# A change to a kernel

A Trainium2 kernel in raw Bass. Each change is traced through the code before it is run; then its result is given, and at the end why.

## The inputs

From the reference program:

~~~python
D_MODEL = 1024
BATCH = 1
SEQ = 1024
DEPTH = 2
HEAD_DIM = 64
N_MIXERS = 2
A_Q_HEADS = 16
A_KV_HEADS = 4
A_HALF_WINDOW = 128
B_GROUPS = ((128, 1), (512, 4), (2048, 16))
B_Q_HEADS = 8
B_KV_HEADS = 2
D_FF = -(-8 * D_MODEL // (3 * 256)) * 256
A_QKV = (A_Q_HEADS + 2 * A_KV_HEADS) * HEAD_DIM
B_QKV = len(B_GROUPS) * (B_Q_HEADS + 2 * B_KV_HEADS) * HEAD_DIM
A_OUT = A_Q_HEADS * HEAD_DIM
B_OUT = B_Q_HEADS * HEAD_DIM
N_A_LAYERS = (DEPTH + 1) // 2
N_B_LAYERS = DEPTH // 2
RMS_EPS = 1e-6
NEG = -1e30
DEPTH_2 = 1
MIX_WIDTH = D_MODEL
SSM_WIDTH = MIX_WIDTH // 2
CONV_WIDTH = MIX_WIDTH - SSM_WIDTH
SSM_GROUP = 16
SSM_N_GROUPS = SSM_WIDTH // SSM_GROUP
SSM_STATE = 64
CONV_HEAD_DIM = 64
CONV_N_HEADS = CONV_WIDTH // CONV_HEAD_DIM
CONV_K = 3
DT_MIN = 0.001
DT_MAX = 0.1
EPS = 1e-6
IN_COLS = 2 * SSM_WIDTH + 4 * CONV_WIDTH
_drawn_inputs = setup_inputs
def setup_inputs(seed=0):
    out = dict(first_inputs(seed))
    for name, value in second_inputs(seed + 1).items():
        if name != "x":
            out[name + "_2"] = value
    return out
def setup_inputs(seed=0):
    import zlib
    import numpy as np
    out = dict(_drawn_inputs(seed))
    spreads = {}
    factors = {'norm_mix': 4.277,
     'a_sink': 62.376,
     'norm_gain_2': 3.372,
     'ssm_a_re_2': 64.0,
     'ssm_a_im_2': 49.672,
     'ssm_log_dt_2': 51.712,
     'ssm_b_re_2': 64.0,
     'ssm_b_im_2': 64.0,
     'ssm_c_re_2': 64.0,
     'ssm_c_im_2': 64.0,
     'ssm_d_2': 3.426,
     'b_glu_2': 200.0,
     'final_norm_gain_2': 23.882}
    for name, (base, spread) in spreads.items():
        noise = np.random.default_rng([zlib.crc32(name.encode()), seed]).standard_normal(out[name].shape)
        drawn = base * np.exp(spread * noise) if base else spread * noise
        out[name] = jnp.asarray(drawn.astype(out[name].dtype))
    for name, factor in factors.items():
        out[name] = (out[name] * factor).astype(out[name].dtype)
    return out
~~~

## The kernel

This version passes the check below. Parts that the changes do not touch are left out, as marked.

~~~python
from contextlib import ExitStack
import concourse.bass as bass
import numpy as np
from concourse import mybir
F32 = mybir.dt.float32
F32R = mybir.dt.float32r
ALU = mybir.AluOpType
ACT = mybir.ActivationFunctionType
P = 128
D = 1024
S = 1024
KC = D // P
ST = S // P
HALF = 512
# ... lines 15 to 21 left out
SW = 512
# ... lines 23 to 28 left out
class Unit:
# ... lines 30 to 45 left out
    def parts(self, n):
        lo, hi = self.window(n)
        shift = 0 if self.pad else self.first // P
        return [(c, n + c + shift) for c in range(self.chunks) if c * P < hi and (c + 1) * P > lo]
# ... lines 50 to 52 left out
    def add(self, name, d, frees=1):
        self.used[d] += 1
        self.of[name] = (d, self.used[d], self.freed[d])
        self.freed[d] += frees
# ... lines 57 to 63 left out
    def add(self, name, s, last, dmas=1):
        self.dmas[s] += dmas
        self.of[name] = (s, self.last[s], 16 * self.dmas[s])
        self.last[s] = last
# ... lines 68 to 71 left out
NF = FF // 256
NORMS = 7
SSM_LOADS = 19
def gate_up_at(g):
    return 0 if g == 0 else 4 + 12 * (g - 1)
def down_at(g):
    return 8 + 12 * g if g < NF - 1 else 4 + 12 * (NF - 1)
def is_up(pos):
    return pos in (2, 3) or pos >= 4 and (pos - 4) % 12 in (2, 3) and pos < down_at(NF - 1)
def freed_at(pos):
    return sum(1 for p in range(pos % 3, pos, 3) if not is_up(p))
TURN = [sum(1 for p in range(4, 28) if p % 3 == d and not is_up(p)) for d in range(3)]
def units():
    a, b = slopes(16), slopes(24)
    out = [Unit(0, j, 0, 1, 3, -P, 0, a[4 * j:4 * j + 4]) for j in range(4)]
    for g, dil in enumerate((1, 4, 16)):
        for j in range(2):
            s = [dil * v for v in b[8 * g + 4 * j:8 * g + 4 * j + 4]]
            wide = dil < 16
            out.append(Unit(1, j, g, dil, 2 if wide else 1, -64 if wide else 0, 64 if wide else 0, s))
# ... lines 92 to 107 stand in the diff
        if u > 0:
            use.add(("ada", 1 + u), 0)
    use.add(("ada", 5), 0)
    for m in range(KC):
        use.add(("wo", 0, m), m % 3)
    use.add(("next ada",), 3)
    norm(1)
    ffn = [len(range(d, 12 * NF, 3)) for d in range(3)]
    ffn_frees = [freed_at(12 * NF + (d - 12 * NF) % 3) for d in range(3)]
    use.block(("ffn", 0), ffn + [5], ffn_frees + [5])
    norm(2)
    for u in range(4, 10):
        for what in ("q0", "q1", "kv", "v"):
            use.add((what, u), 0)
    for g in range(3):
        use.add(("lse", g), g)
    for m in range(4):
        for g in range(3):
            use.add(("alpha", m, g), (3 + 3 * m + g) % 4)
    for m in range(KC):
        use.add(("wo", 1, m), m % 3)
    norm(3)
    use.block(("ffn", 1), ffn + [0], ffn_frees + [0])
    norm(4)
    norm(5)
    for j in range(4):
        for w in range(4):
            use.add(("conv", j, w), w)
        if j == 0:
            use.add(("c^T",), 3)
    for what in ("win", "lag", "z", "u", "u^T"):
        for e in range(4):
            use.add((what, e), e)
    for h in range(2):
        use.add(("w re", h), 2 * h)
        use.add(("w im", h), 2 * h + 1)
    for what in ("y", "y^T", "glu"):
        for e in range(4):
            use.add((what, e), e)
    for m in range(KC):
        use.add(("out", m), m % 3)
    norm(6)
    for t in range(ST):
        use.add(("store", t), t % 3)
    return use.of
def plan_weights():
# ... lines 154 to 173 left out
    for n, (what, last) in enumerate(rest):
        s.add(what, (2 + n) % 3, last)
    return s.of
def two_blocks_kernel(nc, x, c, ada_w, ada_b, norm_mix, norm_ffn, ffn_w_in, ffn_w_out, a_w_in, a_w_out, a_sink,
# ... lines 178 to 183 left out
    with ctx:
        def sb(name, shape, dt=F32):
            return ctx.enter_context(nc.sbuf_tensor(name, shape, dt))
        def sem(name):
            return ctx.enter_context(nc.semaphore(name))
        with ExitStack() as parts:
            def part(name, shape):
                return parts.enter_context(nc.sbuf_tensor(name, shape, F32R))
            hT_high = part("hT_high", [P, KC, S])
# ... lines 193 to 197 left out
            h_low = part("h_low", [P, KC, S])
        hT = sb("hT", [P, KC, S])
# ... lines 200 to 205 left out
        vec = sb("vec", [P, 176])
        cond = sb("cond", [P, KC])
        mod = sb("mod", [P, 2, 48])
        gain = sb("gain", [P, NORMS, KC])
# ... lines 210 to 221 left out
        ADA_B, COND, GAINS, B_GLU, CONV_W = 0, 96, 104, 160, 164
        def places(*sizes):
            at, got = 0, []
            for n in sizes:
                got.append(arena[:, at:at + n])
                at += n
            assert at <= arena_words, (at, arena_words)
            return got
        LAY = []
        for layer, (n_out, width, keys, vals) in enumerate(((8, 384, S, 8), (12, 256, S + P, 9))):
# ... lines 232 to 240 left out
        rows_in = arena[:, 20000:20256].rearrange("p (t f) -> p t f", t=2)
# ... lines 242 to 245 left out
        h_whole = hlow_.rearrange("p (k t) -> p k t", k=KC)
# ... lines 247 to 262 left out
        win = win_.rearrange("p (c r s) -> p c r s", c=NP, r=2)
        zs = zs_.rearrange("p (e t) -> p e t", t=S)
        yT = ph_.rearrange("p (e t) -> p e t", t=S)
        h_flat = hT[:, :, :].rearrange("p k t -> p (k t)")
        u_blk = h_flat[:, 0:4096].rearrange("p (g i h) -> p i g h", g=NG, i=TB)
        uT = h_flat[:, 4096:8192].rearrange("p (g b) -> p g b", g=NG)
        turned = h_flat[:, 0:4096].rearrange("p (r c b) -> p r c b", r=2, c=NP)
        y_blk = h_flat[:, 0:4096].rearrange("p (j f) -> p j f", j=TB)
        s_prev = win_.rearrange("p (r c b) -> p r c b", r=2, c=NP)
        bpow = zs_.rearrange("p (r c i h) -> p r c i h", r=2, c=NP, i=TB)
        by_lag = t_[0:GC, 0:2048].rearrange("p (g j h) -> p g j h", g=NP, j=TB)
        b_raw = lag_[:, 0:512].rearrange("p (r c h) -> p r c h", r=2, c=NP)
        c_raw = lag_[:, 512:1024].rearrange("p (r n s) -> p r n s", r=2, n=2)
        cm_tmp = [lag_[:, 1024 + 768 * i:1024 + 768 * (i + 1)] for i in range(4)]
        small_at = [0]
        def small(n=16):
            small_at[0] += n
            return small_[:, small_at[0] - n:small_at[0]]
        are, aim, ldt, d_in = small(), small(), small(), small(32)
        z_re, z_im, s_cos, s_sin, a_r, a_i = (small() for _ in range(6))
# ... lines 283 to 288 stand in the diff
        cond_ready = sem("cond_ready")
        w_landed = [sem(f"w_landed{s}") for s in range(3)]
        acc_ready = [sem(f"acc_ready{d}") for d in range(4)]
        acc_free = [sem(f"acc_free{d}") for d in range(4)]
        ada_landed = [sem(f"ada_landed{b}") for b in range(5)]
        ada_step = sem("ada_step")
        ada_read = sem("ada_read")
        dve_step = sem("dve_step")
        pool_step = sem("pool_step")
        squares = sem("squares")
        squares_summed = sem("squares_summed")
        dev_ready = sem("dev_ready")
        rstd_ready = sem("rstd_ready")
        scaled = sem("scaled")
        h_ready = sem("h_ready")
        x_ready = sem("x_ready")
        k_ready = sem("k_ready")
        pad_ready = sem("pad_ready")
        bias_ready = sem("bias_ready")
        scores_ready = sem("scores_ready")
# ... lines 309 to 326 left out
        shifted = sem("shifted")
# ... lines 328 to 363 left out
        def as_f32(ap):
            return ap.bitcast(F32)
# ... lines 366 to 372 left out
        def _(sp):
            def into(name):
                s, last, _ = WTS[name]
                if last:
                    d, number = acc_number(last)
                    sp.wait_ge(acc_ready[d], number)
                return wpair[s], w_landed[s]
            def load(name, rows, k):
                w, landed = into(name)
                sp.dma_start(w[:, :].rearrange("p (k n) -> p k n", k=k), rows).then_inc(landed, 16)
            def load_mix(u):
# ... lines 384 to 388 left out
                sp.dma_start(kv[:, :, 0:DH], rows[:, :, ck:ck + DH]).then_inc(landed, 16)
                sp.dma_start(kv[:, :, DH:P], rows[:, :, cv:cv + DH]).then_inc(landed, 16)
            def load_ffn(l):
                lasts, _ = WTS[("ffn", l)]
                used, _ = ACC[("ffn", l)]
                hid_before = 2 * NF * l
                def group(g, s):
                    if s == 2:
                        src, k = wout_rows[l][:, bass.ds(2 * g, 2), :], 2
                    else:
                        src, k = win_rows[l][:, :, bass.ds(256 * g + s * FF, 256)], KC
                    sp.dma_start(wpair[s][:, :].rearrange("p (k n) -> p k n", k=k), src).then_inc(w_landed[s], 16)
                for s in range(2):
                    d, number = acc_number(lasts[s])
                    sp.wait_ge(acc_ready[d], number)
                    group(0, s)
                sp.wait_ge(acc_ready[1], used[1] + 1)
                with sp.Fori(0, NF // 2) as i:
                    for b in range(2):
                        sp.wait_ge(acc_ready[2], 8 * i + (used[2] + 4 * b - 2))
                        group(2 * i + (b + 1), 0)
                        sp.wait_ge(hid_ready, hid_before + 4 * i + (2 * b + 2))
                        group(2 * i + (b + 1), 1)
                        sp.wait_ge(acc_ready[0], used[0] + 8 * i + (2 + 4 * b))
                        group(2 * i + b, 2)
# ... lines 414 to 420 stand in the diff
                at += 8
            for ap in (final_norm, norm_gain_2[0], final_norm_gain_2):
                sp.dma_start(rows_in[at:at + 8, 1, :], ap.rearrange("(m f) -> m f", f=P)).then_inc(small_landed, 16)
                at += 8
# ... lines 425 to 431 stand in the diff
            for n in range(4):
                load(("wo", 0, n), wo_rows[0][:, :, 256 * n:256 * n + 256], KC)
            load_ffn(0)
            for u in range(4, 10):
                load_mix(u)
            for n in range(2):
                load(("wo", 1, n), wo_rows[1][:, :, 512 * n:512 * n + 512], 4)
            load_ffn(1)
            for j in range(4):
                for h, (first, second) in enumerate(((2, 4), (3, 5))):
                    w, landed = into(("conv", j, h))
                    two = w[:, :].rearrange("p (o k n) -> p o k n", o=2, k=KC)
                    for o, part in enumerate((first, second)):
                        at = SW * part + P * j
                        sp.dma_start(two[:, o], in2_rows[:, :, at:at + P]).then_inc(landed, 16)
            for n in range(2):
                load(("z", n), in2_rows[:, :, SW + 256 * n:SW + 256 * n + 256], KC)
            for n in range(2):
                load(("u", n), in2_rows[:, 4 * n:4 * n + 4, 0:SW], 4)
            load(("glu",), glu_rows, 4)
            for n in range(4):
                load(("out", n), out2_rows[:, :, 256 * n:256 * n + 256], KC)
            for t in range(ST):
                sp.wait_ge(acc_free[t % 3], ACC[("store", t)][2] + 1)
                sp.dma_start(out[0, P * t:P * t + P, :], arena[:, 1024 * t:1024 * t + 1024]).then_inc(stored, 16)
            sp.wait_ge(stored, 16 * ST)
        @block.gpsimd
        def _(pool):
            steps = [0]
            def after(ins):
                steps[0] += 1
                ins.then_inc(pool_step, 1)
                pool.wait_ge(pool_step, steps[0])
# ... lines 465 to 510 left out
            pool.wait_ge(acc_free[0], ACC[("ada", 5)][2] + 1)
# ... lines 512 to 544 left out
            for r, (b_ap, c_ap) in enumerate(((ssm_b_re_2, ssm_c_re_2), (ssm_b_im_2, ssm_c_im_2))):
# ... lines 546 to 560 left out
            def square(dst_re, dst_im, re, im):
# ... lines 562 to 564 left out
                nc.gpsimd.tensor_tensor(dst_re, st0, st1, ALU.subtract)
# ... lines 566 to 602 left out
            tt(st0, st0, st1, ALU.subtract)
# ... lines 604 to 616 left out
            def cmul(out_re, out_im, xr, xi, yr, yi, minus=False):
# ... lines 618 to 623 left out
                nc.gpsimd.tensor_tensor(out_re, t[0], t[1], ALU.add if minus else ALU.subtract)
                after(nc.gpsimd.tensor_tensor(out_im, t[3], t[2], ALU.subtract if minus else ALU.add))
# ... lines 626 to 634 left out
            for k in range(7):
                n = 2 ** k
                tr, ti = turn_r[:, 16 * k:16 * k + 16], turn_i[:, 16 * k:16 * k + 16]
                for at in range(0, n, 32):
                    m = min(32, n - at)
                    cmul(phase[:, 0, :, n + at:n + at + m], phase[:, 1, :, n + at:n + at + m],
                         phase[:, 0, :, at:at + m], phase[:, 1, :, at:at + m], turns(tr, m), turns(ti, m))
# ... lines 642 to 649 left out
        def _(pe):
# ... lines 651 to 659 left out
            def dense(dst, chunks, w, src, first=True, last=True):
                for n, k in enumerate(chunks):
# ... lines 662 to 665 left out
            def norm(n):
                dst, ready = take(("norm sum", n))
                pe.wait_ge(squares_summed, (KC - 1) * (n + 1))
                for t in range(ST):
                    mm = nc.tensor.matmul(dst[:, t:t + 1], hT[:, 0, P * t:P * t + P], ones[:, :], start=True, stop=True)
                mm.then_inc(ready, 1)
                dst, ready = take(("norm spread", n))
                pe.wait_ge(rstd_ready, n + 1)
                for t in range(ST):
                    mm = nc.tensor.matmul(dst[:, P * t:P * t + P], rst[:, n, 4, t:t + 1].to_broadcast([P, P]), ident[:, :], start=True, stop=True)
                mm.then_inc(ready, 1)
            def modulation(r, read):
                dst, ready = take(("ada", r))
# ... lines 679 to 684 left out
            def project(u, part):
                lay = LAY[UNITS[u].layer]
                if part < 6:
# ... lines 688 to 693 left out
                    at = P * (part // 2) if part < 4 else 0
                    first = part % 2 == 0
                    if u in (0, 4):
                        pe.wait_ge(h_ready, KC * (2 * UNITS[u].layer) + 4 * (part % 2) + 4)
                    mm = dense(acc[d], range(4 * (part % 2), 4 * (part % 2) + 4), lambda k: w[:, k, at:at + P], lambda k: hT[:, k, :],
# ... lines 699 to 723 left out
            def turn(t):
# ... lines 725 to 729 left out
                for m, (c, _) in enumerate(UNITS[u].parts(n)):
# ... lines 731 to 734 left out
            def outputs(t):
# ... lines 736 to 744 left out
                for m, (_, vt) in enumerate(parts):
# ... lines 746 to 762 left out
            def ffn(l):
                used, freed = ACC[("ffn", l)]
                def at(pos, i):
# ... lines 766 to 768 left out
                def split_products(dst, chunks, high, low, src_high, src_low, wait=None):
                    for n, k in enumerate(chunks):
                        if wait:
                            wait(k)
                        for w, srcs in ((high, (src_high, src_low)), (low, (src_high,))):
                            for m, src in enumerate(srcs):
                                for t in range(2):
                                    mm = nc.tensor.matmul(dst[:, HALF * t:HALF * t + HALF], w(k), src(k)[:, HALF * t:HALF * t + HALF],
                                                          start=n == 0 and w is high and m == 0, stop=k == chunks[-1] and w is low)
                    return mm
                def gate_up(pos, g, i, wait=None):
                    for n, (s, m) in enumerate(((0, 0), (0, 1), (1, 0), (1, 1))):
                        dst, ready = at(pos + n, i)
                        if m == 0:
                            pe.wait_ge(w_split[s], g + (NF * l + 1))
                        low = w_low[s][:, :].rearrange("p (k n) -> p k n", k=KC)
                        high = w_high[:, s].rearrange("p (k n) -> p k n", k=KC)
                        cols = slice(P * m, P * m + P)
                        split_products(dst, range(KC), lambda k: high[:, k, cols], lambda k: low[:, k, cols], lambda k: hT_high[:, k, :],
                                       lambda k: h_low[:, k, :], wait if n == 0 else None).then_inc(ready, 1)
                def down(pos, g, b, i, last=False):
                    pe.wait_ge(w_split[2], g + (NF * l + 1))
                    pe.wait_ge(hid_split, 2 * g + (2 * NF * l + 2))
                    low = w_low[2][:, :].rearrange("p (k n) -> p k n", k=2)
                    high = w_high[:, 2].rearrange("p (k n) -> p k n", k=2)
                    for m in range(KC):
                        if not last and m in (0, 1):
                            pe.wait_ge(hid_ready, 2 * g + (2 * NF * l + 3 + m))
                        dst, ready = at(pos + m, i)
                        cols = slice(P * m, P * m + P)
                        split_products(dst, range(2), lambda k: high[:, k, cols], lambda k: low[:, k, cols], lambda k: hid_high[:, b, k, :],
                                       lambda k: hid_low[:, b, k, :]).then_inc(ready, 1)
                gate_up(0, 0, 0, lambda k: pe.wait_ge(h_ready, KC * (2 * l + 1) + k + 1))
                pe.wait_ge(hid_ready, 2 * NF * l + 2)
                with pe.Fori(0, NF // 2) as i:
                    for b in range(2):
                        gate_up(4 + 12 * b, 2 * i + (1 + b), i)
                        if l == 0 and b == 1:
                            pe.wait_ge(acc_free[3], i + freed[3])
                            pe.wait_ge(ada_read, 8 * i + 36)
                            modulation_sums(acc[3], ada_sum).then_inc(acc_ready[3], 1)
# ... lines 810 to 828 stand in the diff
                dst, ready = take(("wo", 0, m))
                w = weights(("wo", 0, m // 2))[:, :].rearrange("p (k n) -> p k n", k=KC)
                dense(dst, range(KC), lambda k: w[:, k, P * (m % 2):P * (m % 2) + P], lambda k: LAY[0]["oT"][:, k, :]).then_inc(ready, 1)
            dst, ready = take(("next ada",))
            pe.wait_ge(ada_read, 28)
            modulation_sums(dst, ada_sum).then_inc(ready, 1)
            norm(1)
            ffn(0)
            norm(2)
            attention(4, 10)
            pe.wait_ge(lse_ready, 3)
            for g in range(3):
                dst, ready = take(("lse", g))
                for n in range(ST):
                    mm = nc.tensor.transpose(dst[0:8, P * n:P * n + P], lse[:, g, n, :], ident[:, :])
                mm.then_inc(ready, 1)
            for m in range(4):
                for g in range(3):
                    dst, ready = take(("alpha", m, g))
                    pe.wait_ge(share_ready, 1)
# ... lines 849 to 857 left out
            norm(3)
            ffn(1)
            norm(4)
            norm(5)
            pe.wait_ge(h_ready, 40)
            for j in range(4):
                for n in range(4):
                    dst, ready = take(("conv", j, n))
                    w = weights(("conv", j, n // 2))[:, :].rearrange("p (o k n) -> p o k n", o=2, k=KC)
                    dense(dst, range(KC), lambda k: w[:, n % 2, k, :], lambda k: hT[:, k, :]).then_inc(ready, 1)
# ... lines 868 to 875 left out
            for q in range(4):
                dst, ready = take(("win", q))
                for k in range(4):
                    for r in range(2):
                        at = P * (2 * k + r)
                        mm = nc.tensor.transpose(dst[:, at:at + P], bpow[:, r, 4 * q + k, :, :], ident[:, :])
# ... lines 882 to 892 left out
            for e in range(4):
                dst, ready = take(("z", e))
                w = weights(("z", e // 2))[:, :].rearrange("p (k n) -> p k n", k=KC)
                dense(dst, range(KC), lambda k: w[:, k, P * (e % 2):P * (e % 2) + P], lambda k: hT[:, k, :]).then_inc(ready, 1)
            w = [weights(("u", n))[:, :].rearrange("p (k n) -> p k n", k=4) for n in range(2)]
            for d in range(4):
                dst, ready = take(("u", d))
                for i in range(2):
                    for k in range(KC):
                        mm = nc.tensor.matmul(dst[:, HALF * i:HALF * i + HALF], hT[:, k, 2 * d + i::TB], w[k // 4][:, k % 4, :],
# ... lines 903 to 914 left out
            for h in range(2):
                for r, what in enumerate(("w re", "w im")):
# ... lines 917 to 955 left out
            for m in range(KC):
                dst, ready = take(("out", m))
                w2 = weights(("out", m // 2))[:, :].rearrange("p (k n) -> p k n", k=KC)
                at = P * (m % 2)
                if m == 0:
                    pe.wait_ge(conv_ready, 4)
                dense(dst, range(4, 8), lambda k: w2[:, k, at:at + P], lambda k: y_conv[:, k - 4, :], True, False)
                if m == 0:
                    pe.wait_ge(glu_ready, 4)
                dense(dst, range(4), lambda k: w2[:, k, at:at + P], lambda k: y_ssm[:, k, :], False, True).then_inc(ready, 1)
            norm(6)
            pe.wait_ge(h_ready, 48)
            for t in range(ST):
                dst, ready = take(("store", t))
                for k in range(KC):
                    mm = nc.tensor.transpose(dst[:, P * k:P * k + P], hT[:, k, P * t:P * t + P], ident[:, :])
                mm.then_inc(ready, 1)
        @block.scalar
        def _(act):
# ... lines 975 to 978 left out
            def copied(name):
                d, _, freed = ACC[name]
                act.wait_ge(acc_free[d], freed + 1)
            def copy(dst, name, src=None, scale=1.0):
                a = ready(name)
                nc.scalar.activation(dst, a if src is None else src(a), ACT.Copy, scale=scale).then_inc(acc_free[ACC[name][0]], 1)
            def norm(n, wait_chunk):
                for k in range(KC):
                    wait_chunk(k)
                    nc.scalar.activation(hT[:, k, :], xT[:, k, :], ACT.Square).then_inc(squares, 1)
                if n in (1, 3):
                    first_weights(n // 2)
                act.wait_ge(acc_free[3], ACC[("norm sum", n)][2] + 1)
                nc.scalar.activation(dev[:, n, :], var[:, n, :], ACT.Sqrt).then_inc(dev_ready, 1)
                if n < 4:
                    l, at = n // 2, 24 * (n % 2)
                    for k in range(KC):
                        act.wait_ge(scaled, KC * n + k + 1)
                        if n % 2:
                            nc.scalar.activation(hT_high[:, k, :], h_whole[:, k, :], ACT.Identity, bias=mod[:, l, at + k:at + k + 1]).then_inc(shifted, 1)
                            continue
                        nc.scalar.activation(hT[:, k, :], hT[:, k, :], ACT.Identity, bias=mod[:, l, at + k:at + k + 1]).then_inc(h_ready, 1)
            def queries(u, m):
                a = UNITS[u]
                q = LAY[a.layer]["q"]
                copy(in_sequence(q[:, u % 2, m, :], a.dil), (f"q{m}", u), lambda s: by_dilation(s, a.dil), 1 / 8)
# ... lines 1005 to 1035 left out
            def ffn(l):
# ... lines 1037 to 1041 left out
                def gates(pos, b, i, first=False):
                    for m in range(2):
                        at = pos + m
                        d = at % 3
                        if not first:
                            act.wait_ge(hid_ready, 4 * i + (2 * b + 2 * NF * l + m + 1))
                        act.wait_ge(acc_ready[d], 8 * i + (used[d] + at // 3 + 1))
# ... lines 1049 to 1071 left out
            def first_weights(l):
                _, landed = WTS[("ffn", l)]
                d, number = acc_number(("wo", l, KC - 1))
                act.wait_ge(acc_ready[d], number)
                for s in range(2):
                    act.wait_ge(w_landed[s], 16 * (landed[s] + 1))
                    nc.scalar.activation(w_high[:, s], wpair[s][:, :], ACT.Copy).then_inc(w_high_ready[s], 1)
# ... lines 1079 to 1082 left out
            copied(("vectors", 0))
            nc.scalar.activation(cond[:, :], vec[:, COND:COND + KC], ACT.Silu).then_inc(cond_ready, 1)
            for k in range(1, KC, 2):
                copy(xT[:, k, :], ("x", k))
            ready(("x", KC - 1))
            norm(0, lambda k: copied(("x", k)))
            attention(0, 4)
            norm(1, lambda k: copied(("wo", 0, k)))
            ffn(0)
            norm(2, lambda k: ffn_done(0, k))
# ... lines 1093 to 1097 left out
            norm(3, lambda k: copied(("wo", 1, k)))
            ffn(1)
            norm(4, lambda k: ffn_done(1, k))
# ... lines 1101 to 1104 left out
            norm(5, lambda k: act.wait_ge(x_ready, k + 1))
            for j in range(4):
                if j:
                    act.wait_ge(conv_ready, j)
                copy(conv_y, ("conv", j, 0))
                copied(("conv", j, 1))
                nc.scalar.activation(conv_y, conv_v[:, 0:S], ACT.Copy, scale=vec[:, CONV_W + j:CONV_W + j + 1]).then_inc(conv_tap, 1)
                copied(("conv", j, 2))
# ... lines 1113 to 1116 left out
            for d in (0, 2):
                copy(u_blk[:, 2 * d:2 * d + 2], ("u", d), lambda s: s.rearrange("p (i g h) -> p i g h", i=2, g=NG))
            for d in (0, 2):
                copy(uT[:, 8 * d:8 * d + 8, :].rearrange("p g b -> p (g b)"), ("u^T", d))
# ... lines 1121 to 1124 left out
            for f in (0, 2):
                copy(yT[:, f, :].rearrange("p (b j) -> p j b", j=TB), ("y^T", f), lambda s: s.rearrange("p (j b) -> p j b", j=TB))
            for e in range(4):
                if e >= 2:
                    act.wait_ge(glu_ready, e - 1)
                nc.scalar.activation(tmp[e % 2], ready(("glu", e)), ACT.Sigmoid, bias=vec[:, B_GLU + e:B_GLU + e + 1]).then_inc(acc_free[e], 1)
            norm(6, lambda k: copied(("out", k)))
            for t in range(0, ST, 2):
                copy(arena[:, S * t:S * t + S], ("store", t))
        @block.vector
        def _(dve):
            steps = [0]
            def after(ins):
                steps[0] += 1
                ins.then_inc(dve_step, 1)
                dve.wait_ge(dve_step, steps[0])
# ... lines 1141 to 1144 left out
            def copied(name):
                d, _, freed = ACC[name]
                dve.wait_ge(acc_free[d], freed + 1)
            def free(name):
                return acc_free[ACC[name][0]]
            def copy(dst, name, src=None):
                a = ready(name)
                nc.vector.tensor_copy(dst, a if src is None else src(a)).then_inc(free(name), 1)
            def piece(buf, dst, landed, value, step, read):
                dve.wait_ge(landed, value)
                nc.vector.tensor_scalar(dst, buf[:, 0, :], cond[:, 0:1], None, ALU.mult).then_inc(ada_step, 1)
                for k in range(1, KC):
                    dve.wait_ge(ada_step, step + k)
                    nc.vector.scalar_tensor_tensor(dst, buf[:, k, :], cond[:, k:k + 1], dst, ALU.mult, ALU.add).then_inc(
                        ada_step if k < KC - 1 else ada_read, 1)
            def modulation(r):
                name = ("ada", r)
                nc.vector.tensor_tensor(mod[:, 0, 8 * r:8 * r + 8], ready(name)[:, 0:8], vec[:, 8 * r:8 * r + 8], ALU.add).then_inc(free(name), 1)
            def sum_squares(n, k):
                if k > 0:
                    dve.wait_ge(squares, KC * n + k + 1)
                    if (KC - 1) * n + k > 1:
# ... lines 1167 to 1181 stand in the diff
                after(nc.vector.tensor_tensor(r[1], r[0], r[0], ALU.mult))
# ... lines 1183 to 1200 stand in the diff
                for half in range(2):
                    dst = lay["k"][DH * half:DH * half + DH, u % 2, a.pad:a.pad + S]
                    nc.vector.tensor_copy(in_sequence(dst, a.dil), by_dilation(src[0:DH], a.dil)).then_inc(k_ready, 1)
                nc.vector.tensor_copy(in_sequence(lay["vT"][0:DH, a.pad:a.pad + S], a.dil), by_dilation(src[DH:P], a.dil)).then_inc(acc_free[0], 1)
            def values(u):
                a = UNITS[u]
                copy(LAY[a.layer]["v"][:, u % 2, 0:a.vtiles, :].rearrange("p n d -> p (n d)"), ("v", u), lambda s: s[:, 0:DH * a.vtiles])
            def biased(t):
                u, n = t // 8, t % 8
                a, lay = UNITS[u], LAY[UNITS[u].layer]
                ti = t if a.layer == 0 else t - 32
                lo, hi = a.window(n)
                if n == 0:
                    dve.wait_ge(bias_ready, 4 * (u + 1))
                if t >= 2:
                    dve.wait_ge(pt_ready, t - 1)
                if a.layer == 1 and a.chunks == 2:
                    if lo > 0:
                        nc.vector.memset(lay["s"][:, t % 2, :, 0:lo], 0.0)
                    if hi < P * a.chunks:
                        nc.vector.memset(lay["s"][:, t % 2, :, hi:P * a.chunks], 0.0)
                for h in range(4):
                    e = 4 * t + h
                    at = S + HALF * (e % 2)
                    start = sink[:, 4 * a.head + h:4 * a.head + h + 1] if a.layer == 0 else LOWEST
                    dve.wait_ge(scores_ready, e + 1)
                    nc.vector.tensor_tensor_reduce(out=lay["s"][:, t % 2, h, lo:hi], in0=psum[:, at + lo:at + hi], in1=lay["bias"][:, u % 2, h, lo:hi],
# ... lines 1228 to 1296 left out
            def ffn(l):
                used, freed = ACC[("ffn", l)]
                def weights_low(s, g):
                    dve.wait_ge(w_high_ready[s], g + (NF * l + 1))
                    w = wpair[s][:, :]
                    nc.vector.tensor_tensor(w_low[s][:, :], w, as_f32(w_high[:, s]), ALU.subtract).then_inc(w_split[s], 1)
                def hidden(pos, b, i, g):
# ... lines 1304 to 1308 left out
                    for m in range(2):
                        dve.wait_ge(hid_high_ready, 2 * g + (2 * NF * l + m + 1))
                        v = hid[:, b, m, :]
                        nc.vector.tensor_tensor(hid_low[:, b, m, :], v, as_f32(hid_high[:, b, m, :]), ALU.subtract).then_inc(hid_split, 1)
                def down(pos, i, last=False):
                    for k in range(KC):
                        d, number = (pos + k) % 3, (pos + k) // 3
                        dve.wait_ge(acc_ready[d], 8 * i + (used[d] + number + 1))
                        nc.vector.scalar_tensor_tensor(xT[:, k, :], acc[d], mod[:, l, 40 + k:41 + k], xT[:, k, :], ALU.mult, ALU.add).then_inc(acc_free[d], 1)
                        if last:
                            sum_squares(2 * l + 2, k - 1)
                def modulation_sums(i):
                    dve.wait_ge(acc_ready[3], i + (used[3] + 1))
                    at = 8 * i + 8
                    nc.vector.tensor_tensor(mod[:, 1, bass.ds(at, 8)], acc[3][:, 0:8], vec[:, bass.ds(8 * i + 56, 8)], ALU.add).then_inc(acc_free[3], 1)
# ... lines 1324 to 1328 left out
                    if l == 0 and b == 1:
                        modulation_sums(i)
                    if not last:
                        weights_low(0, 2 * i + (b + 2))
                    down(8 + 12 * b, i)
                    if not last:
                        weights_low(1, 2 * i + (b + 2))
                hidden(0, 0, 0, 0)
                weights_low(0, 1)
                weights_low(1, 1)
                with dve.Fori(0, NF // 2 - 1) as i:
                    for b in range(2):
                        half(b, i)
                half(0, NF // 2 - 1)
                half(1, NF // 2 - 1, True)
                weights_low(2, NF - 1)
                down(down_at(NF - 1), 0, True)
            def first_weights(l):
                for s in range(2):
                    dve.wait_ge(w_high_ready[s], NF * l + 1)
# ... lines 1349 to 1357 stand in the diff
                if m % 2:
# ... lines 1359 to 1368 stand in the diff
            for k in range(KC):
                add_product(("wo", 0, k), k, mod[:, 0, 16 + k:17 + k])
                sum_squares(1, k - 1)
# ... lines 1372 to 1378 stand in the diff
            dve.wait_ge(log_ready, 1)
            for g in range(3):
                nc.vector.tensor_tensor(lse[:, g].rearrange("p n (j h) -> p j n h", j=2), loglen[:, 2 * g:2 * g + 2],
                                        stat_n[:, 16 * g:16 * g + 16, :].rearrange("p (j n) h -> p j n h", j=2), ALU.subtract).then_inc(lse_ready, 1)
            for g, dil in enumerate((1, 4, 16)):
                copy(by_dilation(lseT[:, g], dil), ("lse", g), lambda s: in_sequence(s[0:8], dil))
            for g in range(3):
                copied(("lse", g))
            after(nc.vector.tensor_tensor(top, lseT[:, 0], lseT[:, 1], ALU.max))
            after(nc.vector.tensor_tensor(top, top, lseT[:, 2], ALU.max))
            for g in range(3):
                nc.vector.tensor_tensor(lseT[:, g], lseT[:, g], top, ALU.subtract).then_inc(log_diff, 1)
            dve.wait_ge(share_exp, 1)
            after(nc.vector.tensor_tensor(esum, lseT[:, 0], lseT[:, 1], ALU.add))
            after(nc.vector.tensor_tensor(esum, esum, lseT[:, 2], ALU.add))
            after(nc.vector.reciprocal(esum, esum))
            for g in range(3):
                ins = nc.vector.tensor_tensor(lseT[:, g], lseT[:, g], esum, ALU.mult)
            ins.then_inc(share_ready, 1)
            for m in range(4):
                for g in range(3):
                    name = ("alpha", m, g)
                    nc.vector.tensor_tensor(mix_tmp[:, g], LAY[1]["oT"][:, 4 * g + m, :], ready(name), ALU.mult).then_inc(free(name), 1)
                copied(("alpha", m, 2))
                after(nc.vector.tensor_tensor(mix_tmp[:, 3], mix_tmp[:, 0], mix_tmp[:, 1], ALU.add))
                nc.vector.tensor_tensor(LAY[1]["oT"][:, m, :], mix_tmp[:, 3], mix_tmp[:, 2], ALU.add).then_inc(mixed, 1)
                dve.wait_ge(mixed, m + 1)
            for k in range(KC):
# ... lines 1407 to 1413 stand in the diff
            nc.vector.reciprocal(inv, den).then_inc(inv_ready, 1)
            dve.wait_ge(x_ready, KC)
            norm(5)
            after(nc.vector.memset(conv_v[:, 0:2], 0.0))
            for j in range(4):
                def tap(k):
                    at = CONV_W + 4 * k + j
                    return vec[:, at:at + 1]
                copied(("conv", j, 0))
                nc.vector.tensor_tensor(conv_v[:, 2:2 + S], conv_y, ready(("conv", j, 1)), ALU.mult).then_inc(acc_free[1], 1)
                dve.wait_ge(conv_tap, j + 1)
                after(nc.vector.scalar_tensor_tensor(conv_y, conv_v[:, 1:1 + S], tap(1), conv_y, ALU.mult, ALU.add))
                after(nc.vector.scalar_tensor_tensor(conv_y, conv_v[:, 2:2 + S], tap(2), conv_y, ALU.mult, ALU.add))
                nc.vector.tensor_tensor(conv_y, conv_y, ready(("conv", j, 2)), ALU.mult).then_inc(acc_free[2], 1)
                copied(("conv", j, 3))
                nc.vector.tensor_tensor(y_conv[:, j, :], conv_y, conv_v[:, 2:2 + S], ALU.mult).then_inc(conv_ready, 1)
                if j == 0:
                    c_rows = ready(("c^T",))[:, 0:512].rearrange("p (r c h) -> p r c h", r=2, c=NP)
                    nc.vector.tensor_copy(cpow[:, 0, :, 0, :], c_rows[:, 0]).then_inc(c_ready, 1)
                    nc.vector.tensor_scalar(cpow[:, 1, :, 0, :], c_rows[:, 1], -1.0, None, ALU.mult).then_inc(acc_free[3], 1)
            for q in range(4):
                copy(win[:, 4 * q:4 * q + 4].rearrange("p c r s -> p (c r s)"), ("win", q))
            dve.wait_ge(conv_ready, 4)
            for half in range(2):
                if half:
                    dve.wait_ge(lag_landed, 16 * TB)
                for d in range(2):
                    copy(by_lag[:, 8 * d:8 * d + 8].rearrange("p g j h -> p (g j h)"), ("lag", 2 * half + d), lambda s: s[0:GC])
                copied(("lag", 2 * half + 1))
# ... lines 1443 to 1447 left out
            for d in (1, 3):
                copy(u_blk[:, 2 * d:2 * d + 2], ("u", d), lambda s: s.rearrange("p (i g h) -> p i g h", i=2, g=NG))
            for d in (1, 3):
                copy(uT[:, 8 * d:8 * d + 8, :].rearrange("p g b -> p (g b)"), ("u^T", d))
# ... lines 1452 to 1454 left out
            for h in range(2):
# ... lines 1456 to 1464 left out
                copied(("w im", h))
                after(nc.vector.tensor_tensor(turned[:, 1, c8, :], t1, t0, ALU.subtract))
# ... lines 1467 to 1473 left out
            for h in range(2):
# ... lines 1475 to 1478 left out
                for r, (p0, p1, op) in enumerate(((pc, ps, ALU.subtract), (ps, pc, ALU.add))):
# ... lines 1480 to 1483 left out
            for f in (1, 3):
                copy(yT[:, f, :].rearrange("p (b j) -> p j b", j=TB), ("y^T", f), lambda s: s.rearrange("p (j b) -> p j b", j=TB))
            for e in range(4):
                if e % 2 == 0:
                    copied(("y^T", e))
                copied(("glu", e))
                after(nc.vector.tensor_tensor(tmp[e % 2], tmp[e % 2], yT[:, e, :], ALU.mult))
                nc.vector.tensor_tensor(y_ssm[:, e, :], tmp[e % 2], zs[:, e, :], ALU.mult).then_inc(glu_ready, 1)
            for m in range(KC):
                name = ("out", m)
                nc.vector.tensor_tensor(xT[:, m, :], xT[:, m, :], ready(name), ALU.add).then_inc(free(name), 1)
                sum_squares(6, m - 1)
            norm(6)
            for t in range(1, ST, 2):
                copy(arena[:, S * t:S * t + S], ("store", t))
# ... lines 1499 to 1502 left out
def kernel(**inputs):
# ... lines 1504 to 1513 left out
    for i, (shape, dtype) in enumerate(_OUTS):
# ... lines 1515 to 1519 left out
~~~

## The check

Each version is built for the chip and then run in the instruction-level simulator with its race detector on. The run must end, and the outputs must be finite and agree with the reference within bounds. A version can fail by a data race, a semaphore race, a deadlock, NaN or inf, wrong values, a read of memory that it has not written, or a refusal by the build. The simulator fills memory that was never written with NaN and refuses most reads of bytes that still belong to an earlier tile. The race detector takes semaphore waits and drains, with what follows from them, as order. Queue order serves between TensorE's matmuls and transposes, except in the row-tile case below; on another engine it does not order a compute instruction's write after an earlier compute instruction's read, whatever the distance. It also counts as data races, when nothing orders them, two engines on one PSUM bank and 32-partition quadrant, reads included; two matmuls from different row tiles of one tiling mode into one bank and quadrant; and two Pool instructions in which different Q7 cores both read or both write the same 16 partitions, the cores being counted from each operand's start partition. A wait on an engine's compute instruction covers its earlier compute instructions. Most reads of SBUF or PSUM bytes last written under another tensor's name are refused, padding included.

## Change 1, to the kernel above

~~~diff
--- before.py
+++ after.py
@@ -92,16 +92,16 @@
     return out
 def plan_accumulators():
     use = Ledger()
-    for t in range(2):
-        use.add(("vectors", t), 3)
+    use.add(("vectors", 0), 3)
     for c in range(KC):
         use.add(("x", c), c % 3)
+    use.add(("vectors", 1), 3)
     def norm(n):
         use.add(("norm sum", n), 3)
         use.add(("norm spread", n), 2, frees=0)
+    norm(0)
     use.add(("ada", 0), 3)
     use.add(("ada", 1), 3)
-    norm(0)
     for u in range(4):
         for what in ("q0", "q1", "kv", "v"):
             use.add((what, u), 0)
@@ -283,6 +283,7 @@
         in_r, in_i, mag, mag8 = (small() for _ in range(4))
         dt, angle, den, inv, st0, st1, st2, st3 = (small() for _ in range(8))
         turn_r, turn_i = small(7 * 16), small(7 * 16)
+        cond_landed = sem("cond_landed")
         small_landed = sem("small_landed")
         x_landed = sem("x_landed")
         const_ready = sem("const_ready")
@@ -414,7 +415,8 @@
                 sp.wait_ge(acc_ready[0], used[0] + 4 * (NF - 1) + 2)
                 group(NF - 1, 2)
             for n, (ap, r) in enumerate(((ada_b.rearrange("l (m f) -> (l m) f", f=P), 96), (c.rearrange("o (m f) -> (o m) f", f=P), 8))):
-                sp.dma_start(rows_in[96 * n:96 * n + r, 0, :], ap).then_inc(small_landed, 16)
+                sp.dma_start(rows_in[96 * n:96 * n + r, 0, :], ap).then_inc(cond_landed, 16)
+            sp.dma_start(hT[:, :, :], x[0].rearrange("(t p) d -> p t d", p=P)).then_inc(x_landed, 16)
             at = 0
             for ap in (norm_mix[0:1], norm_ffn[0:1], norm_mix[1:2], norm_ffn[1:2]):
                 sp.dma_start(rows_in[at:at + 8, 1, :], ap.rearrange("o (m f) -> (o m) f", f=P)).then_inc(small_landed, 16)
@@ -425,7 +427,6 @@
             sp.dma_start(rows_in[56:60, 1, :], b_glu_2[0].rearrange("(m f) -> m f", f=P)).then_inc(small_landed, 16)
             sp.dma_start(rows_in[60:72, 1, :], conv_w_2[0].rearrange("k (m f) -> (k m) f", f=P)).then_inc(small_landed, 16)
             sp.dma_start(sink[:, :], a_sink.to_broadcast([P, 16])).then_inc(small_landed, 16)
-            sp.dma_start(hT[:, :, :], x[0].rearrange("(t p) d -> p t d", p=P)).then_inc(x_landed, 16)
             for u in range(4):
                 load_mix(u)
             sp.wait_ge(ada_read, 20)
@@ -810,19 +811,22 @@
                         down(8 + 12 * b, 2 * i + b, b, i)
                 down(down_at(NF - 1), NF - 1, 0, 0, True)
             pe.wait_ge(const_ready, 2)
-            pe.wait_ge(small_landed, 16 * 12)
-            for n, r in enumerate((104, 72)):
+            def vectors(n, r):
                 dst, ready = take(("vectors", n))
                 nc.tensor.transpose(dst[:, 0:r], rows_in[0:r, n, :], ident[0:r, 0:r]).then_inc(ready, 1)
+            pe.wait_ge(cond_landed, 16 * 2)
+            vectors(0, 104)
             pe.wait_ge(x_landed, 16)
             for k in range(KC):
                 dst, ready = take(("x", k))
                 for t in range(ST):
                     mm = nc.tensor.transpose(dst[:, P * t:P * t + P], hT[:, t, P * k:P * k + P], ident[:, :])
                 mm.then_inc(ready, 1)
+            pe.wait_ge(small_landed, 16 * 10)
+            vectors(1, 72)
+            norm(0)
             for r in range(2):
                 modulation(r, 2 * r + 2)
-            norm(0)
             attention(0, 4)
             pe.wait_ge(o_read, 64)
             for m in range(KC):
@@ -1167,15 +1171,14 @@
                         dve.wait_ge(squares_summed, (KC - 1) * n + k - 1)
                     nc.vector.tensor_tensor(hT[:, 0, :], hT[:, 0, :], hT[:, k, :], ALU.add).then_inc(squares_summed, 1)
             def norm(n):
+                deviations(n)
+                if n in (1, 3):
+                    first_weights(n // 2)
+                normalise(n)
+            def deviations(n):
                 sum_squares(n, KC - 1)
                 a = ready(("norm sum", n))
                 nc.vector.tensor_scalar(var[:, n, :], a[:, 0:ST], 1.0 / D, EPS, ALU.mult, ALU.add).then_inc(acc_free[3], 1)
-                g = vec[:, GAINS + 8 * n:GAINS + 8 * n + 8]
-                if n < 4:
-                    l, at = n // 2, 24 * (n % 2) + 8
-                    after(nc.vector.scalar_tensor_tensor(gain[:, n, :], mod[:, l, at:at + 8], 1.0, g, ALU.add, ALU.mult))
-                else:
-                    after(nc.vector.tensor_copy(gain[:, n, :], g))
                 dve.wait_ge(dev_ready, n + 1)
                 r = [rst[:, n, i, :] for i in range(5)]
                 after(nc.vector.reciprocal(r[0], dev[:, n, :]))
@@ -1183,18 +1186,28 @@
                 after(nc.vector.tensor_tensor(r[2], r[1], var[:, n, :], ALU.mult))
                 after(nc.vector.tensor_scalar(r[3], r[2], -0.5, 1.5, ALU.mult, ALU.add))
                 nc.vector.tensor_tensor(r[4], r[0], r[3], ALU.mult).then_inc(rstd_ready, 1)
+            def normalise(n):
+                g = vec[:, GAINS + 8 * n:GAINS + 8 * n + 8]
+                if n < 4:
+                    l, at = n // 2, 24 * (n % 2) + 8
+                    after(nc.vector.scalar_tensor_tensor(gain[:, n, :], mod[:, l, at:at + 8], 1.0, g, ALU.add, ALU.mult))
+                else:
+                    after(nc.vector.tensor_copy(gain[:, n, :], g))
                 spread = ready(("norm spread", n))
+                def low(k):
+                    dve.wait_ge(shifted, KC * (n // 2) + k + 1)
+                    v, shift = h_whole[:, k, :], mod[:, n // 2, 24 + k:25 + k]
+                    nc.vector.scalar_tensor_tensor(h_low[:, k, :], v, shift, as_f32(hT_high[:, k, :]), ALU.add, ALU.subtract).then_inc(h_ready, 1)
                 for k in range(KC):
                     dst = xT if n == 4 else h_whole if n in (1, 3) else hT
                     done = scaled if n < 4 else x_ready if n == 4 else h_ready
                     nc.vector.scalar_tensor_tensor(dst[:, k, :], xT[:, k, :], gain[:, n, k:k + 1], spread, ALU.mult, ALU.mult).then_inc(done, 1)
                     if n == 4:
                         sum_squares(5, k - 1)
+                    if n in (1, 3) and k > 0:
+                        low(k - 1)
                 if n in (1, 3):
-                    for k in range(KC):
-                        dve.wait_ge(shifted, KC * (n // 2) + k + 1)
-                        v, shift = h_whole[:, k, :], mod[:, n // 2, 24 + k:25 + k]
-                        nc.vector.scalar_tensor_tensor(h_low[:, k, :], v, shift, as_f32(hT_high[:, k, :]), ALU.add, ALU.subtract).then_inc(h_ready, 1)
+                    low(KC - 1)
             def keys_values(u):
                 a, lay = UNITS[u], LAY[UNITS[u].layer]
                 src = ready(("kv", u))
@@ -1349,9 +1362,12 @@
                     w = wpair[s][:, :]
                     nc.vector.tensor_tensor(w_low[s][:, :], w, as_f32(w_high[:, s]), ALU.subtract).then_inc(w_split[s], 1)
             copy(vec[:, 0:104], ("vectors", 0), lambda s: s[:, 0:104])
-            copy(vec[:, 104:176], ("vectors", 1), lambda s: s[:, 0:72])
             for k in range(0, KC, 2):
                 copy(xT[:, k, :], ("x", k))
+            copy(vec[:, 104:176], ("vectors", 1), lambda s: s[:, 0:72])
+            for k in range(1, KC - 1):
+                sum_squares(0, k)
+            deviations(0)
             dve.wait_ge(cond_ready, 1)
             for m in range(4):
                 piece(ada_start[:, m], ada_acc[:, HALF * (m % 2):HALF * (m % 2) + HALF], ada_landed[m], 16, 7 * m, m)
@@ -1359,10 +1375,8 @@
                     modulation(m // 2)
             for k in range(1, KC, 2):
                 copied(("x", k))
-            for k in range(1, KC - 1):
-                sum_squares(0, k)
-            norm(0)
-            dve.wait_ge(small_landed, 16 * 12)
+            normalise(0)
+            dve.wait_ge(small_landed, 16 * 10)
             attention(0, 4)
             modulation(5)
             next_modulation(range(KC), -1)
@@ -1372,7 +1386,6 @@
             name = ("next ada",)
             nc.vector.tensor_tensor(mod[:, 1, 0:8], ready(name)[:, 0:8], vec[:, 48:56], ALU.add).then_inc(free(name), 1)
             norm(1)
-            first_weights(0)
             ffn(0)
             norm(2)
             attention(4, 10)
@@ -1407,7 +1420,6 @@
                 add_product(("wo", 1, k), k, mod[:, 1, 16 + k:17 + k])
                 sum_squares(3, k - 1)
             norm(3)
-            first_weights(1)
             ffn(1)
             norm(4)
             dve.wait_ge(den_ready, 1)
~~~

### Trace

1. The diff, hunk by hunk.
 - Ledger: `("vectors", 1)` moves after the x entries, and `norm(0)` moves before `("ada", 0)` and `("ada", 1)`. This touches accumulators 3 and 2.
 - A new semaphore, `cond_landed`.
 - SP: the `ada_b` and `c` row loads now increment `cond_landed`, and the x load moves ahead of the small loads.
 - PE: `vectors(0)`, x transposes, `vectors(1)`, `norm(0)`, then `modulation(0)` and `modulation(1)`.
 - DVE `norm` splits into `deviations`, `first_weights` (n = 1, 3) and `normalise`. The gain computation moves behind the rstd chain, and `low(k-1)` interleaves with the scaling.
 - DVE start: the second vectors copy, `sum_squares(0, ...)` and `deviations(0)` come before the four pieces, and `normalise(0)` comes after them.
 - The separate `first_weights(0)` and `first_weights(1)` calls go. The sink wait becomes `16 * 10`.

2. Do the ledger and PE order agree? On accumulator 3 the freed-before values become vectors 0: 0, vectors 1: 1, norm sum 0: 2, ada 0: 3, ada 1: 4. PE takes them in that same order. ACT waits `ACC[("norm sum", n)][2] + 1` = 3 for `var`, which is the third increment of `acc_free[3]` (copy, copy, var). The spread takes accumulator 2 after x2 and x5 are freed. The counts agree.

3. Do the load counts agree? `cond_landed` gets two increments of 16, and PE waits `16 * 2`. `small_landed` gets 4 + 3 norm rows, b_glu, conv_w and sink, which is 10, matching `16 * 10` on PE and DVE. Both waits ask for the full total, so no partial count can satisfy them. Left-out lines might also name `small_landed`; nothing printed does.

4. Could the new start deadlock? DVE copies vectors 0, x0, x2, x4, x6 and vectors 1, then waits for squares. ACT does the Silu after `copied(("vectors", 0))`, copies the odd x chunks, and squares chunk k once `copied(("x", k))` holds. `sum_squares(0, 1)` needs squares 2, and the last, k = 7, needs squares 8. PE's norm sum waits `squares_summed` 7, which DVE supplies before it asks for `ready(("norm sum", 0))`. ACT then gives `dev_ready` 1, DVE gives `rstd_ready` 1, and PE spreads. Only then does PE wait in `modulation(0)` for `ada_read` 2, and DVE's pieces supply it. The chain is acyclic.

5. ACT squares overwrite hT while it holds x. Are PE's transposes finished? ACT executes `ready(("x", KC - 1))` before `norm(0, ...)`, and by the Trainium skill's TensorE page matmuls complete in program order, so x7's completion covers the rest. `vectors(1)` reads `rows_in` in the arena, not hT. That closes it.

6. The interleaved `low`. For n = 1, k = 1, DVE scales chunk 1 and then `low(0)` waits `shifted` 1. ACT raises that after `scaled` 9, which DVE gave at k = 0. The middle trip `low(3)` waits 4, supplied after `scaled` 12. The final `low(7)` waits 8. For n = 3 the waits run from 9 to 16. The wait on `shifted` orders DVE's read of `h_whole` after its own write through ACT, and also orders ACT's read of the chunk before `h_low` is written. Chunks k and k-1 are disjoint.

7. `first_weights` now runs between `deviations` and `normalise`. ACT issues its own `first_weights` before the Sqrt that gives `dev_ready`, so DVE finds `w_high_ready` already on its way. No wait turns back on itself.

8. The gain operands in the new place. `normalise(n)` begins with `after(nc.vector.scalar_tensor_tensor(gain[:, n, :], mod[:, l, at:at + 8], 1.0, g, ALU.add, ALU.mult))`. For n = 0 this is l = 0, at = 8, so it reads `mod[:, 0, 8:16]` and `vec[:, 104:112]`.
 The vec bytes come from DVE's vectors 1 copy, which increments `acc_free[3]` to 2. PE waits for that value to take norm sum 0, and DVE waits for norm sum 0 in `deviations(0)`. That operand is ordered.

9. Who writes `mod[:, 0, 8:16]`? At m = 3, `modulation(1)` runs `nc.vector.tensor_tensor(mod[:, 0, 8 * r:8 * r + 8], ...)` with r = 1, incrementing `acc_free[3]` from 4 to 5. Does DVE wait on anything that follows that increment before the gain? The lines between are `for k in range(1, KC, 2): copied(("x", k))`, whose waits are on `acc_free[1]`, `acc_free[0]`, `acc_free[2]` and `acc_free[1]` for ACT's x copies, long finished. None follows `modulation(1)`. The gain comes next, and `ready(("norm spread", 0))` stands after it; besides, PE issued that spread before `ada 0`, so it could not cover the write.

10. What ordered it before? In the old ledger norm sum 0 came after ada 1, so PE's take waited for `acc_free[3]` to include `modulation(1)`, and DVE's `ready(("norm sum", 0))` carried that back ahead of the gain. Moving the norm sum before ada removes this path.

11. Can DVE queue order stand in? The Trainium skill's VectorE page says the drain between DVE operations does not make a same-engine read-after-write safe without a semaphore. Here the write and read are consecutive vector instructions over the same 8 columns on all 128 partitions. The `after` on the gain orders only what follows it.

12. Later norms for comparison: norm 1 still has its norm sum between the modulation writes and the gain, because `deviations(1)` comes directly before `first_weights` and `normalise(1)`. The fault is local to n = 0.

13. Weighing: the counts, accumulator order and interleaving hold. The pair `modulation(1)` write and gain read of `mod[:, 0, 8:16]` is unordered on every schedule, and comes before any output could be compared. Stale values might also follow, but the detector would meet the data race first.

Verdict before the run: it fails with a data race (chance of passing: 5 in 100).

### Result

The version failed with a data race.

~~~text
RaceCondition: Single-core race (core 0)
READ(mod) without proper synchronization with prior op WRITE(mod) which is DVE instruction #53, but this READ is only synchronized with DVE instructions through #52.
Prior Instruction I-8631 : DVE TensorTensor wait:S[acc_ready3]>=5 out=[dt.float32@mod_set+8:[[96, 128], [1, 8]]] in=[dt.float32@psum_set+3072:[[4096, 128], [1, 8]], dt.float32@vec_set+8:[[176, 128], [1, 8]]] op=AluOpType.add  update:S[acc_free3]++1
Current Instruction I-8636 : DVE TensorScalarPtr wait:S[acc_free1]>=3 out=[dt.float32@gain_set:[[56, 128], [1, 8]]] in=[dt.float32@mod_set+8:[[96, 128], [1, 8]], 1, dt.float32@vec_set+104:[[176, 128], [1, 8]]] op0=AluOpType.add reverse0=False op1=AluOpType.mult reverse1=False apply_transpose=False is_tensor_scalar_addr=False is_scalar_tensor_tensor=True is_tensor_tensor_scan=False negate_second_output=False  update:S[dve_step]++1
~~~

## Trying a fix

Step 9 found it: instruction #53, I-8631, is `modulation(1)` writing `mod[:, 0, 8:16]`; I-8636 is the gain read, whose `acc_free1>=3` belongs to `copied(("x", 7))`. The repair needs a DVE wait for `acc_free3` at 5 before `normalise(0)`.

~~~diff
--- before.py
+++ after.py
@@ -1376,4 +1376,5 @@
             for k in range(1, KC, 2):
                 copied(("x", k))
+            copied(("ada", 1))
             normalise(0)
             dve.wait_ge(small_landed, 16 * 10)
~~~

`copied(("ada", 1))` waits for `acc_free[3]` to reach 4 + 1, the increment carried by the write itself, so the gain read follows it. That increment is already queued ahead on DVE and depends on nothing after it, so no deadlock arises. Later increments of this semaphore in the printed lines follow the wait. Norms 1 to 3 keep their norm sum between write and gain. The remaining risk is a second fault, likely only in left-out lines that use the arena or the reordered loads. Chance of passing: 88 in 100.

The patched version passed the check.

The run confirms that waiting on `modulation(1)`'s own increment closes the fault; the patched version was not run on a chip. The patch cures it. The new ledger order, the early `deviations(0)` and the interleaved `low` all stay, and the gain gives up only an early start that was not safe. No printed line shows another place to mend. The forecast's remaining risk was a guess at left-out lines, and no fault showed there.

## Why change 1 failed

The deciding rule is the one that step 11 takes from the Trainium skill's VectorE page: neither queue order nor the drain between DVE operations makes a same-engine read-after-write safe, so the reader has to follow a wait that covers its producer, on the producer's own increment or on that of a later compute instruction of its engine, or an explicit drain. Before the change the norm sum's later turn on accumulator 3 gave that order by the way. The page measured stale reads on trn2 between neighbouring VectorE instructions, so a chip is likely harmed; not run.

The trace in hindsight. The trace's forecast was right. Steps 9 and 10 decided it, by finding the unordered pair and the ledger order that had protected it; step 11 supplied the rule. The bodies of `take`, `modulation` on PE and `ready` are left out, so steps 2, 4 and 10 rest on the names and the ledger for them. Steps 3, 6, 7 and 12 closed doubts about load counts, `low`, `first_weights` and later norms; the patched version, one line away, raises none of them in the simulator.

To carry over. When a change moves an accumulator's turn earlier in a ledger or splits a routine around a semaphore wait, list which earlier writes that wait had ordered by the way, and check that each later read, on the same VectorE queue too, still follows a wait that covers its producer or an explicit drain.
